# A change to a kernel

A Trainium2 kernel in raw Bass. Each change is traced through the code before it is run; then its result is given, and at the end why.

## The inputs

From the reference program:

~~~python
D_MODEL = 2048
BATCH = 1
SEQ = 128
DEPTH = 1
DEC_BATCH = 1
DEC_SEQ = 256
PAST_LEN = 128
GRID_W = 64
D_MIX = D_MODEL
GLA_WIDTH = D_MIX // 2
GLA_HEADS = 4
GLA_DV = GLA_WIDTH // GLA_HEADS
GLA_DK = GLA_DV // 2
GLA_KDIM = GLA_HEADS * GLA_DK
GLA_RANK = 16
GLA_TAU = 16.0
GLA_CHUNK = 64
HY_WIDTH = D_MIX - GLA_WIDTH
HY_ORDER = 2
HY_SHORT = 3
HY_BANDS = 16
HY_PE_DIM = 1 + 2 * HY_BANDS
HY_FILTER_HIDDEN = 64
HY_TARGET = 1e-2
HY_FAST_PCT = 0.3
HY_SLOW_PCT = 1.5
N_GROUPS = 4
EXP_PER_GROUP = 4
N_EXPERTS = N_GROUPS * EXP_PER_GROUP
TOP_K_IN_GROUP = 2
D_EXPERT = D_MODEL // 4
N_IN_COLS = 2 * GLA_KDIM + 2 * GLA_WIDTH + 2 * GLA_RANK + (HY_ORDER + 1) * HY_WIDTH
EPS = 1e-6
kernel_name = 'hybrid_gla_hyena_hmoe_diffusion_step'
~~~

The reference program's inputs, by name, type and shape:

~~~text
x_prompt: float32 [1, 128, 2048]
x_sample: float32 [1, 256, 2048]
c: float32 [1, 2048]
state_gla_fwd: float32 [1, 1, 4, 128, 256]
state_gla_bwd: float32 [1, 1, 4, 128, 256]
c_ctx: float32 [2048]
w_ada: float32 [1, 2048, 12288]
b_ada: float32 [1, 12288]
g_pre_mix: float32 [1, 2048]
g_post_mix: float32 [1, 2048]
g_pre_ffn: float32 [1, 2048]
g_post_ffn: float32 [1, 2048]
w_in: float32 [1, 2048, 6176]
w_dec_f: float32 [1, 16, 512]
b_dec_f: float32 [1, 512]
w_dec_b: float32 [1, 16, 512]
b_dec_b: float32 [1, 512]
g_gla: float32 [1, 256]
hy_conv_w: float32 [1, 3, 3072]
hy_conv_b: float32 [1, 3072]
hy_w1: float32 [1, 33, 64]
hy_b1: float32 [1, 64]
hy_w2: float32 [1, 64, 64]
hy_b2: float32 [1, 64]
hy_w3: float32 [1, 64, 4096]
hy_freq: float32 [1, 64]
hy_bias: float32 [1, 2, 1024]
g_hy: float32 [1, 1024]
w_out: float32 [1, 2048, 2048]
w_router_grp: float32 [1, 2048, 4]
b_router_grp: float32 [1, 4]
w_router_exp: float32 [1, 2048, 16]
b_router_exp: float32 [1, 16]
w_exp_gate: float32 [1, 16, 2048, 512]
w_exp_up: float32 [1, 16, 2048, 512]
w_exp_down: float32 [1, 16, 512, 2048]
~~~

## The kernel

This version passes the check below. Parts that the changes do not touch are left out, as marked.

~~~python
import math
from contextlib import ExitStack
import numpy as np
import concourse.bass as bass
from concourse import mybir
F32 = mybir.dt.float32
I32 = mybir.dt.int32
ALU = mybir.AluOpType
ACT = mybir.ActivationFunctionType
AX = mybir.AxisListType
P = 128
D = 2048
KT = D // P
SEQ, DEC = 128, 256
NT = (SEQ + DEC) // P
TOK = NT * P
COND = [0, 1, 1]
HEADS, DK, DV, CHUNK = 4, 128, 256, 64
NCH = TOK // CHUNK
# ... lines 20 to 25 left out
NG, EPG = 4, 4
NE = NG * EPG
# ... lines 28 to 34 left out
BLK = 64
MAXB = NE + (2 * TOK - 2) // BLK
# ... lines 37 to 51 left out
def shape_constants():
    ident = np.eye(P, dtype=np.float32)
    tri = np.triu(np.ones((P, P), np.float32), 1)
    sel = np.zeros((P, 2, P), np.float32)
    for j in range(4):
        for c in range(2):
            sel[32 * j + c, c] = 1
# ... lines 59 to 65 stand in the diff
    masks[:, 0] = same & (i[:, None] <= i[None, :])
    masks[:, 1] = same & (i[:, None] >= i[None, :])
    dft = np.zeros((P, len(FWD) + len(INV), P), np.float64)
    for s in SEQS:
        n = P * len(s["tiles"])
        for a, t in enumerate(s["tiles"]):
            taps = a * P + i
            for part, fn in (("re", np.cos), ("im", np.sin)):
                for b, r in enumerate(s[part]):
                    w = (b * P + i + 0.5) * np.pi / n
                    dft[:, FWD[t, r]] = fn(taps[:, None] * w[None, :])
                    dft[:, INV[r, t]] = fn(w[:, None] * taps[None, :]) / n
    pe, decay = np.zeros((PE_DIM, TOK), np.float32), np.zeros((P, NT, HYW), np.float32)
    bands = np.linspace(1e-4, BANDS - 1, BANDS, dtype=np.float32).astype(np.float64)
    rate = np.abs(np.linspace(math.log(1e-2) / 1.5, math.log(1e-2) / 0.3, HYW, dtype=np.float32))
    for s in SEQS:
        n = P * len(s["tiles"])
        for a, t in enumerate(s["tiles"]):
            taps = (a * P + i).astype(np.float64)
            ang = (2 * np.pi * taps / n)[:, None] * bands
            t01 = taps / (n - 1)
# ... lines 87 to 92 stand in the diff
    def op(self, ins, sem=None):
        sem = self.step if sem is None else sem
        ins.then_inc(sem, 1)
        self.n[sem.name] = self.n.get(sem.name, 0) + 1
        self.last = (sem, self.n[sem.name])
    def sync(self):
        self.e.wait_ge(*self.last)
# ... lines 100 to 103 left out
AT_MOD = AT_HT + KT * TOK
AT_GAIN = AT_MOD + 6 * NCOL
# ... lines 106 to 108 left out
def build(nc, T):
    ctx = ExitStack()
    with ctx:
        def sb(name, shape, dt=F32):
            return ctx.enter_context(nc.sbuf_tensor("s_" + name, shape, dt))
        sems = {}
        def S(name):
            if name not in sems:
                sems[name] = ctx.enter_context(nc.semaphore(name))
            return sems[name]
        mem = sb("mem", [P, MEM])
        ring_mem = mem[:, 0:AT_ARENA]
        arena = mem[:, AT_ARENA:AT_HT]
# ... lines 122 to 128 stand in the diff
        attm = sb("attm", [P, 2, 2, P])
        sT = sb("sT", [P, KT, 32])
        modT = sb("modT", [P, 2, 2, KT])
        colA = sb("colA", [P, 50])
        colB = sb("colB", [P, 96])
        hdn = sb("hdn", [HID, TOK])
        stat = sb("stat", [P, 64])
# ... lines 136 to 147 stand in the diff
            assert start + n <= ARENA, (start, n)
            v = arena[0:rows, start:start + n]
            if len(shape) == 1:
                return v
            names = "abcde"[:len(shape)]
            sizes = dict(zip(names, shape))
            return v.rearrange(f"p ({' '.join(names)}) -> p {' '.join(names)}", **sizes)
        x_sb = region(2 * MIX, NT, D)
        y_sb = region(3 * MIX, NT, D)
        h_tm = region(0, NT, D)
        w1s = region(24576, HID, rows=PE_DIM)
        w2s = region(24640, HID, rows=HID)
        pe_sb = region(24704, TOK, rows=PE_DIM)
        ftmp = region(25088, 2, TOK, rows=HID)
        rowsA = region(25856, P, rows=50)
        rowsB = region(25984, P, rows=96)
        wlr = region(21504, KT, 2 * RANK)
# ... lines 165 to 171 stand in the diff
        Pb = [region(MIX + 3072 * d, HEADS, TOK) for d in range(2)]
        Bb = [region(MIX + 1536 + 3072 * d, HEADS, TOK) for d in range(2)]
        ksT = [region(2 * MIX + 1536 * d, NT, HEADS * DK) for d in range(2)]
        vtm = region(2 * MIX + 3072, NT, HEADS * DV)
        gtm = region(3 * MIX, NT, HEADS * DV)
        Sst = region(21504, 2, 6, DV)
        zx = region(0, 3, NT, HALF)
        hyT = region(4608, 4, TOK)
        Gs = region(MIX, NROW, HALF)
        ff = region(MIX + 3072, NT, 2, HALF)
        fs = region(MIX + 6144, NT, HALF)
        Yb = region(MIX + 3072, NROW, HALF)
        tA = region(MIX + 6144, HALF)
        tB = region(MIX + 6144 + 512, HALF)
        dft = region(MIX + 7680, 20, P)
        decay = region(16384, NT, HALF)
        z2 = region(21504, NT, 2, HALF)
        w3 = region(24576, 2, HALF, rows=HID)
        biasr = region(25600, HALF)
        def at(start, *shape, rows=P):
            v = mem[0:rows, start:start + int(np.prod(shape))]
            names = "abc"[:len(shape)]
            return v.rearrange(f"p ({' '.join(names)}) -> p {' '.join(names)}", **dict(zip(names, shape)))
        wr = at(AT_GAIN, KT, 32)
        br = mem[:, AT_GAIN + 512:AT_GAIN + 512 + NG + NE]
        rt_at = [AT_GAIN + 544]
        rT = region(23040, TOK)
        def small(*shape):
            v = at(rt_at[0], *shape)
            rt_at[0] += int(np.prod(shape))
            assert rt_at[0] <= MEM
            return v
        r_log, r_ex, r_grp = small(NT, NG + NE), small(2, NT, 4), small(NT, 4)
# ... lines 205 to 212 stand in the diff
            return mem[:, MOE_SLOTS[i]:MOE_SLOTS[i] + SLOT].rearrange("p (k n) -> p k n", k=8 if j < 4 else 2)
        hgT = at(43008, KT, BLK)
        heT = at(43008 + KT * BLK, 4, BLK)
        hg = at(AT_MOD, D, rows=BLK)
        he = at(AT_MOD + D, DE, rows=BLK)
        sg = at(AT_GAIN + 512, DE, rows=BLK)
        ysl = at(AT_GAIN + 1024, 2, NCOL)
        yga = [[region((2 * t + r) * D, D) for r in range(2)] for t in range(NT)]
# ... lines 221 to 227 stand in the diff
        def nth_read(reader, key):
            names = used[uses[key][0]]
            return sum(reader in uses[k][1] for k in names[:uses[key][2]])
        def wait_read(eng, reader, key):
            eng.wait_ge(S(f"free_{reader}{uses[key][0]}"), nth_read(reader, key))
        def take(pe, bank, key, readers=("dve",)):
            assert key not in uses, key
            if used[bank]:
                for r in uses[used[bank][-1]][1]:
                    wait_read(pe, r, used[bank][-1])
            uses[key] = (bank, readers, len(used[bank]) + 1)
            used[bank].append(key)
        def filled(key):
            return S(f"full{uses[key][0]}")
        def read(eng, key):
            bank, _, nth = uses[key]
            eng.wait_ge(S(f"full{bank}"), nth)
            return bank
        def freed(reader, key):
            return S(f"free_{reader}{uses[key][0]}")
# ... lines 248 to 255 left out
        def slot_done(ins, key=None):
# ... lines 257 to 260 left out
            else:
                ins.then_inc(filled(key), 1)
                released.append((filled(key), uses[key][2]))
# ... lines 264 to 276 left out
        def _(pe):
            mm, tr = nc.tensor.matmul, nc.tensor.transpose
# ... lines 279 to 281 left out
            tr(ps[:, 5, 0:50], rowsA, ident[0:50, 0:50]).then_inc(filled("colA"), 1)
            pe.wait_ge(S("in_rowsB"), 32)
            take(pe, 4, "colB")
            tr(ps[:, 4, 0:96], rowsB, ident[0:96, 0:96]).then_inc(filled("colB"), 1)
            pe.wait_ge(S("in_mlp"), 16 * 6)
            take(pe, 3, "hid1")
            mm(ps[0:HID, 3, 0:TOK], w1s, pe_sb, start=True, stop=True).then_inc(filled("hid1"), 1)
            ada_at = [0]
            def ada_step():
# ... lines 291 to 293 left out
                for n in range(8):
# ... lines 295 to 300 left out
                    if k == KT - 1 and n == 3:
                        m.then_inc(filled(key), 1)
                slot_done(m, key if k == KT - 1 else None)
            def x_turn(kt):
# ... lines 305 to 307 left out
                m.then_inc(filled(f"xT{kt}"), 1)
            pe.wait_ge(S("sT_ready"), 2)
            for k in range(KT):
                ada_step()
                if k == KT - 8:
                    pe.wait_ge(S("hid_ready"), 1)
                    take(pe, 3, "hid2")
                    mm(ps[0:HID, 3, 0:TOK], w2s, ftmp[:, 1, :], start=True, stop=True).then_inc(filled("hid2"), 1)
# ... lines 316 to 319 left out
            def mod_columns(q, bank):
# ... lines 321 to 323 left out
                m.then_inc(filled(f"modT{q}"), 1)
# ... lines 325 to 328 left out
            def project(key, kind, w, col0, readers=("act",), ada=(0, 0), between=None,
                        banks=(0, 1, 2, 3)):
                n = 4 if kind == "fm" else NT
                for kh in range(2):
                    v = next_slot(pe, w_block(w, kh * 8 * P, col0))
                    for m_ in range(n):
# ... lines 335 to 347 left out
                        if kh == 1 and m_ < n - 1:
                            m.then_inc(filled(bk), 1)
# ... lines 350 to 361 left out
            m.then_inc(filled("lr"), 1)
            wait_read(pe, "act", "lr")
            pe.wait_ge(S("in_dec"), 128)
            for d in range(2):
                for h in range(HEADS):
                    take(pe, 4 + h % 2, f"la{d}{h}", ("act", "dve"))
                    mm(ps[:, 4 + h % 2, 0:TOK], wdec[:, d, h * DK:(h + 1) * DK], lrT,
                       start=True, stop=True).then_inc(filled(f"la{d}{h}"), 1)
# ... lines 370 to 372 left out
            for d in range(2):
                pe.wait_ge(S("ks_ready"), d + 1)
                for t in range(NT):
# ... lines 376 to 378 left out
                    m.then_inc(filled(f"ks{d}{t}"), 1)
            project("g0", "tm", w_in, COL_G, ada=(1, 2))
            project("g1", "tm", w_in, COL_G + NCOL, ada=(1, 2))
            def gla_updates(h):
                wait_read(pe, "act", "ks12")
                wait_read(pe, "act", "v1_2")
                for i in range(5):
                    for d in range(2):
# ... lines 387 to 391 left out
                        m.then_inc(filled(f"upd{h}{i}{d}"), 1)
            def gla_scores(h, t):
# ... lines 394 to 397 left out
                m.then_inc(filled(f"att{h}{t}"), 1)
            def gla_output(h, t):
# ... lines 400 to 413 left out
                m.then_inc(filled(f"o{h}{t}"), 1)
# ... lines 415 to 421 left out
            def hy_turn(hb, part):
                wait_read(pe, "dve", f"hy{hb}{part}_3")
                for t in range(NT):
# ... lines 425 to 428 left out
                    m.then_inc(filled(key), 1)
            def transform(src, rows, tiles, key, bank, readers):
# ... lines 431 to 434 left out
                m.then_inc(filled(key), 1)
            def filter_taps(ho):
# ... lines 437 to 439 left out
                for t in range(NT):
                    for d in range(2):
                        take(pe, 4 + d, f"f{ho}{t}{d}")
                        mm(ps[:, 4 + d, :], hdn[:, t * P:(t + 1) * P], w3[:, d, :], start=True,
                           stop=True).then_inc(filled(f"f{ho}{t}{d}"), 1)
            def filter_norms(ho):
                pe.wait_ge(S("absf_ready"), NT * (ho + 1))
                for s, q in enumerate(SEQS):
# ... lines 448 to 451 left out
                    m.then_inc(filled(f"norm{ho}{s}"), 1)
# ... lines 453 to 464 left out
            def long_conv(ho):
# ... lines 466 to 477 left out
                for s, q in enumerate(SEQS):
                    rows = q["re"] + q["im"]
                    pe.wait_ge(S("Y_ready"), 6 * ho + (2, 6)[s])
                    for t in q["tiles"]:
# ... lines 482 to 485 left out
                        m.then_inc(filled(f"c{ho}{t}"), 1)
# ... lines 487 to 500 left out
            for g in range(2):
                pe.wait_ge(*((S("ygla_ready"), NT * HEADS), (S("yhy_ready"), NT))[g])
                for kt in range(8):
# ... lines 504 to 508 left out
                    m.then_inc(filled(f"yT{g}{kt}"), 1)
# ... lines 510 to 517 left out
            for t in range(NT):
                pe.wait_ge(S("x2_scaled"), t + 1)
                for g in range(4):
                    key, bank = f"h2T{t}{g}", (0, 1, 2, 4)[g]
                    take(pe, bank, key, ("act" if g % 2 == 0 else "dve",))
                    for i in range(4):
                        kt = 4 * g + i
                        m = tr(ps[:, bank, i * P:(i + 1) * P], h_tm[:, t, kt * P:(kt + 1) * P], ident)
                    m.then_inc(filled(key), 1)
# ... lines 527 to 529 left out
            take(pe, 5, "routerT", ("act",))
            for k in range(KT):
                j = k % 4
                m = mm(ps[32 * j:32 * j + 32, 5, 0:TOK], wr[:, k, :], hT[:, k, :], start=(k < 4), stop=(k >= KT - 4),
                       skip_group_check=True)
            m.then_inc(filled("routerT"), 1)
            def turn_back(t):
                for g in range(4):
                    key, bank = f"h2{t}{g}", (0, 1, 2, 4)[g]
                    take(pe, bank, key, ("act",))
                    for i in range(4):
                        m = tr(ps[:, bank, i * P:(i + 1) * P], hT[:, 4 * g + i, t * P:(t + 1) * P], ident)
                    m.then_inc(filled(key), 1)
            turn_back(0)
            wait_read(pe, "act", "routerT")
            take(pe, 6, "router")
            for t in range(NT):
                m = mm(ps[:, 6, t * 32:t * 32 + 32], rT[:, t * P:(t + 1) * P], total, start=True, stop=True,
                       skip_group_check=True)
            m.then_inc(filled("router"), 1)
# ... lines 550 to 552 left out
            take(pe, 3, "rank")
            for t in range(NT):
                for s in range(t + 1):
                    mm(ps[:, 3, t * NE:(t + 1) * NE], tri if s == t else ones[:, :], r_pair[:, s, :], start=(s == 0),
                       stop=(s == t), skip_group_check=True)
            for s in range(NT):
                m = mm(ps[:, 3, NT * NE:(NT + 1) * NE], ones[:, :], r_pair[:, s, :], start=(s == 0),
                       stop=(s == NT - 1), skip_group_check=True)
            m.then_inc(filled("rank"), 1)
            def turn_rows():
                for i in range(2):
                    for q in range(8):
# ... lines 565 to 573 stand in the diff
            pe.wait_ge(S("x_gathered"), 16)
            turn_rows()
            def weights_in(e, j):
                i = LOADS_A_EXPERT * e + j
                pe.wait_ge(S(f"w{i % len(MOE_SLOTS)}"), 16 * (i // len(MOE_SLOTS) + 1))
            def expert_block(e, b):
                pe.wait_ge(S("he_ready"), b + 1)
                pe.wait_ge(S("x_turned"), b * 2 + 2)
                for kh in range(2):
                    for which in range(2):
                        weights_in(e, 2 * kh + which)
                    for k in range(8):
                        for which in range(2):
                            half = slice(BLK * which, BLK * (which + 1))
                            m = mm(ps[half, 0, :], hgT[:, kh * 8 + k, :], weights(e, 2 * kh + which)[:, k, :],
# ... lines 589 to 596 left out
                for q in range(4):
                    m = tr(ps[:, 1, q * BLK:(q + 1) * BLK], he[:, q:DE:4], ident[0:BLK, 0:BLK])
# ... lines 599 to 602 left out
                for kh in range(2):
                    weights_in(e, 4 + kh)
                    for k in range(2):
                        for n in range(4):
                            half = slice(BLK * (n % 2), BLK * (n % 2 + 1))
                            m = mm(ps[half, 4 + n // 2, :], heT[:, 2 * kh + k, :],
                                   weights(e, 4 + kh)[:, k, n * NCOL:(n + 1) * NCOL],
                                   start=(kh + k == 0), stop=(kh + k == 2), skip_group_check=True)
# ... lines 611 to 617 stand in the diff
            pe.wait_ge(S("y_read_act"), nblk + 1)
            pe.wait_ge(S("y_read_dve"), nblk + 1)
            pe.nop(nofuse=True)
            for c in range(2):
                for j in range(4):
                    key = f"gate1{j}{c}"
                    take(pe, 4 * c + j, key)
                    mm(ps[:, 4 * c + j, :], sel[32 * j:32 * j + 2, c, :], mod[32 * j:32 * j + 2, 5, :],
                       start=True, stop=True).then_inc(filled(key), 1)
        @block.sync
        def _(sp):
            sp.dma_start(rowsA[0:16, :], T["c_ctx"].rearrange("(k p) -> k p", p=P)).then_inc(S("in_rowsA"), 16)
            sp.dma_start(rowsA[16:32, :], T["c"][0].rearrange("(k p) -> k p", p=P)).then_inc(S("in_rowsA"), 16)
            sp.dma_start(rowsA[32:40, :], T["g_hy"][0].rearrange("(k p) -> k p", p=P)).then_inc(S("in_rowsA"), 16)
            sp.dma_start(rowsA[40:42, :], T["g_gla"][0].rearrange("(k p) -> k p", p=P)).then_inc(S("in_rowsA"), 16)
            sp.dma_start(rowsA[42:46, :], T["b_dec_f"][0].rearrange("(k p) -> k p", p=P)).then_inc(S("in_rowsA"), 16)
            sp.dma_start(rowsA[46:50, :], T["b_dec_b"][0].rearrange("(k p) -> k p", p=P)).then_inc(S("in_rowsA"), 16)
            sp.dma_start(base[:, :], T["k_base"]).then_inc(S("in_base"), 16)
            for i, src in enumerate(loads):
                if i >= RING:
                    sp.wait_ge(*released[i - RING])
# ... lines 639 to 641 left out
                sp.dma_start(v, src).then_inc(S(f"ring{i % RING}"), 16)
            wu, wg, wd = T["w_exp_up"][0], T["w_exp_gate"][0], T["w_exp_down"][0]
            def load_weights(e, j):
# ... lines 645 to 649 left out
                sp.dma_start(weights(e, j), w).then_inc(S(f"w{i}"), 16)
            for s in range(RING):
                sp.wait_ge(*released[max(i for i in range(len(loads)) if i % RING == s)])
                load_weights(0, s)
            wait_read(sp, "dve", "c32")
            load_weights(0, 3)
            sp.wait_ge(S("x2_ready"), NT)
            load_weights(0, 4)
            for t in range(NT):
                wait_read(sp, "act", f"h2{t}3")
                sp.dma_start(h_dram[t * P:(t + 1) * P, :], h_tm[:, t, :]).then_inc(S("h_stored"), 16)
            sp.wait_ge(filled("router"), uses["router"][2])
            load_weights(1, 1)
            load_weights(1, 2)
            sp.wait_ge(S("h_stored"), 16 * NT)
            load_weights(0, 5)
# ... lines 666 to 672 stand in the diff
                        sp.wait_ge(S(f"used{j}"), done + 1)
                        sp.nop(nofuse=True)
                        load_weights(*divmod(later, LOADS_A_EXPERT))
            for t in range(NT):
                sp.wait_ge(S("out_ready"), t + 1)
                sp.dma_start(out_rows[t], yga[t][0]).then_inc(S("out_done"), 16)
            sp.wait_ge(S("out_done"), 16 * NT)
        @block.gpsimd
        def _(pool):
            g = Engine(pool, S("pool_step"))
            g.op(nc.gpsimd.memset(sT[:, :, :], 0.0), S("sT_zero"))
            g.op(nc.gpsimd.memset(mod[:, :, :], 0.0), S("rows_zero"))
            g.op(nc.gpsimd.memset(gain[:, :, :], 0.0), S("rows_zero"))
            g.op(nc.gpsimd.memset(wdec, 0.0), S("wdec_zero"))
# ... lines 687 to 694 stand in the diff
            bias = T["b_ada"][0].rearrange("(q j n) -> j q n", j=4, n=NCOL)
            for c in range(2):
                pool.dma_start(mod[c:P:32, :, :], bias).then_inc(S("in_rows"), 16)
            for i, name in enumerate(("g_pre_mix", "g_post_mix", "g_pre_ffn", "g_post_ffn")):
# ... lines 699 to 702 left out
                           ).then_inc(S("in_lr"), 16)
            pool.wait_ge(S("wdec_zero"), 1)
            for j in range(4):
                r = 32 * j
# ... lines 707 to 719 stand in the diff
                for d, name in enumerate(("new_fwd", "new_bwd")):
                    pool.dma_start(T[name][0, 0, h], Sst[:, d, 1, :]).then_inc(S("state_out"), 16)
            for i in range(3):
                rows = slice((NE * BLK) + i * DEC, (NE * BLK) + (i + 1) * DEC)
                pool.dma_start(y_dram[rows, :], T["x_sample"][0]).then_inc(S("y_filled"), 16)
# ... lines 725 to 747 left out
            pool.dma_start(wr[:, :, 0:NG], wrg.rearrange("(k p) n -> p k n", p=P)).then_inc(S("in_router"), 16)
            pool.dma_start(wr[:, :, NG:NG + NE], wre.rearrange("(k p) n -> p k n", p=P)).then_inc(S("in_router"), 16)
            pool.dma_start(br[:, 0:NG], T["b_router_grp"].broadcast_to([P, NG])).then_inc(S("in_router"), 16)
            pool.dma_start(br[:, NG:NG + NE], T["b_router_exp"].broadcast_to([P, NE])).then_inc(S("in_router"), 16)
            for t in range(NT):
                pool.dma_start(x_sb[:, t, :], x_rows[t]).then_inc(S("in_x_again"), 16)
            pool.wait_ge(S("gate_rows"), 32)
            wait_read(pool, "act", "yT17")
# ... lines 756 to 779 stand in the diff
            for t in range(NT):
                for r in range(2):
                    pool.indirect_dma_start(out=yga[t][r], out_offset=None, in_=y_dram,
                                            in_offset=bass.IndirectOffsetOnAxis(ap=slot_i[:, r, t:t + 1], axis=0)
                                            ).then_inc(S(f"y_gathered{t}{r}"), 16)
        @block.scalar
        def _(act):
# ... lines 787 to 805 left out
            def squares(src, junk, col):
                a.sync()
                a.op(A(junk, src, ACT.Square, accum_out=stat[:, col:col + 1]))
# ... lines 809 to 819 left out
            def h_columns(name):
                for kt in range(KT):
                    b = read(act, f"{name}{kt}")
                    a.op(A(hT[:, kt, :], ps[:, b, 0:TOK], ACT.Copy), freed("act", f"{name}{kt}"))
# ... lines 824 to 899 left out
            def h_columns2(t):
                for g in (0, 2):
                    b = read(act, f"h2T{t}{g}")
                    for i in range(4):
                        kt = 4 * g + i
                        a.op(A(hT[:, kt, t * P:(t + 1) * P], ps[:, b, i * P:(i + 1) * P], ACT.Identity,
                               bias=modT[:, 0, COND[t], kt:kt + 1], scale=modT[:, 1, COND[t], kt:kt + 1]),
                             freed("act", f"h2T{t}{g}") if i == 3 else None)
# ... lines 908 to 915 left out
            for nb in range(4):
                for t in range(NT):
                    key = f"wo{nb}_{t}"
                    b = read(act, key)
# ... lines 920 to 923 left out
                    a.op(A(h_tm[:, t, nb * NCOL:(nb + 1) * NCOL], ps[:, b, :], ACT.Square,
                           accum_out=stat[:, c:c + 1]), freed("act", key))
# ... lines 926 to 929 left out
            b = read(act, "routerT")
            a.op(A(rT, ps[:, b, 0:TOK], ACT.Copy), freed("act", "routerT"))
            def h_rows(t):
                for g in range(4):
                    b = read(act, f"h2{t}{g}")
                    a.op(A(h_tm[:, t, g * NCOL:(g + 1) * NCOL], ps[:, b, :], ACT.Copy), freed("act", f"h2{t}{g}"))
            h_rows(0)
            act.wait_ge(S("exp_arg"), 1)
            a.op(A(r_ex.rearrange("p a t e -> p (a t e)"), r_ex.rearrange("p a t e -> p (a t e)"), ACT.Exp), S("exp_done"))
            h_rows(1)
            h_rows(2)
            def turned(value):
                for i in range(2):
                    act.wait_ge(S("x_turns"), value + i)
# ... lines 944 to 950 stand in the diff
            turned(2)
            with act.Fori(0, nblk) as b:
                act.wait_ge(S("used3"), b + 2)
                act.wait_ge(S("he_ready"), b + 1)
                A(sg, ps[BLK:2 * BLK, 0, :], ACT.Silu).then_inc(S("sg_ready"), 1)
# ... lines 956 to 961 left out
                rows = y_dram[bass.ds(b * BLK, BLK), :].rearrange("r (a c n) -> r a c n", a=2, c=2)
                for c in range(2):
                    act.dma_start(rows[:, :, c, :], ysl[c * BLK:(c + 1) * BLK, :, :]).then_inc(S("y_stored"), 16)
# ... lines 965 to 970 left out
        def _(dve):
# ... lines 972 to 980 left out
            b = read(dve, "colA")
            v.op(ve.tensor_copy(colA[:, :], ps[:, b, 0:50]), freed("dve", "colA"))
            b = read(dve, "colB")
            v.op(ve.tensor_copy(colB[:, :], ps[:, b, 0:96]), freed("dve", "colB"))
            def sine_argument(key, bcol):
                b = read(dve, key)
                u, n = ftmp[:, 0, :], ftmp[:, 1, :]
                v.op(ve.tensor_scalar(u, ps[0:HID, b, 0:TOK], fcol[:, bcol:bcol + 1], fcol[:, 2:3], ALU.add, ALU.mult),
                     freed("dve", key))
                v.sync()
                v.op(ve.tensor_scalar(n, u, 1 / (2 * math.pi), MAGIC, ALU.mult, ALU.add))
                v.sync()
                v.op(ve.tensor_scalar(n, n, MAGIC, None, ALU.subtract))
# ... lines 994 to 1043 left out
            for d in range(2):
# ... lines 1045 to 1052 left out
                v.op(ve.tensor_tensor(chunks(Tb[d]), last, chunks(Bb[d]), ALU.subtract), S("decay_sums"))
# ... lines 1054 to 1065 left out
            def state_updates(h):
                for i in range(5):
# ... lines 1068 to 1071 left out
                    for d in range(2):
                        c, old, new = SCAN[d][i]
                        key = f"upd{h}{i}{d}"
                        upd, sem = ps[:, read(dve, key), 0:DV], freed("dve", key)
                        if old is None:
                            v.op(ve.tensor_copy(Sst[:, d, new, :], upd), sem)
                        else:
                            v.op(ve.scalar_tensor_tensor(out=Sst[:, d, new, :], in0=Sst[:, d, old, :],
                                                         scalar=decs[:, d, h, c:c + 1], in1=upd, op0=ALU.mult,
                                                         op1=ALU.add), sem)
                    v.sync()
            def mask_scores(h, t):
                b = read(dve, f"att{h}{t}")
                for d in range(2):
                    v.op(ve.copy_predicated(attm[:, t % 2, d, :], masks[:, d, :], ps[:, b, d * P:(d + 1) * P]),
                         freed("dve", f"att{h}{t}") if d == 1 else None)
            def gate_output(h, t):
                b = read(dve, f"o{h}{t}")
                o = gtm[:, t, h * DV:(h + 1) * DV]
                v.op(ve.tensor_tensor(o, ps[:, b, 0:DV], o, ALU.mult), freed("dve", f"o{h}{t}"))
            def gla_head(h):
                state_updates(h)
                mask_scores(h, 0)
                for t in range(NT):
                    if t + 1 < NT:
# ... lines 1097 to 1103 stand in the diff
                    key, c = f"hy{hb}{part}_{m_}", part * 8 + hb * 4 + m_
                    b = read(dve, key)
                    wait_read(dve, "act", key)
                    u, y = ps[:, b, 0:TOK], hyT[:, m_, :]
                    uw = u[:, SEQ:TOK].rearrange("p (r s) -> p r s", s=CHUNK)
                    yw = y[:, SEQ:TOK].rearrange("p (r s) -> p r s", s=CHUNK)
                    for tap, w in ((0, colB[:, c:c + 1]), (2, colB[:, 48 + c:49 + c])):
                        to = lambda n: slice(1, n) if tap == 0 else slice(0, n - 1)
                        fr = lambda n: slice(0, n - 1) if tap == 0 else slice(1, n)
                        v.op(ve.scalar_tensor_tensor(out=y[:, to(SEQ)], in0=u[:, fr(SEQ)], scalar=w, in1=y[:, to(SEQ)],
                                                     op0=ALU.mult, op1=ALU.add))
                        v.op(ve.scalar_tensor_tensor(out=yw[:, :, to(CHUNK)], in0=uw[:, :, fr(CHUNK)], scalar=w,
                                                     in1=yw[:, :, to(CHUNK)], op0=ALU.mult, op1=ALU.add),
                             freed("dve", key) if tap == 2 else None)
                        if tap == 0:
                            v.sync()
            def filters(ho):
                dve.wait_ge(S("in_decay"), 16 * (ho // 2 + 1))
                for t in range(NT):
                    for d in range(2):
                        b = read(dve, f"f{ho}{t}{d}")
                        v.op(ve.tensor_tensor(ff[:, t, d, :], ps[:, b, :], decay[:, t, :], ALU.mult),
                             freed("dve", f"f{ho}{t}{d}"))
                for t in range(NT):
                    dve.wait_ge(S("abs_done"), 2 * (NT * ho + t + 1))
                    v.op(ve.tensor_tensor(fs[:, t, :], fs[:, t, :], Gs[:, t, :], ALU.add), S("absf_ready"))
                for s in range(2):
                    b = read(dve, f"norm{ho}{s}")
                    v.op(ve.reciprocal(Gs[:, 3 + s, :], ps[:, b, :]), freed("dve", f"norm{ho}{s}"))
# ... lines 1133 to 1141 left out
                for q in SEQS:
                    f0 = ff[0:1, q["tiles"][0], 0, :]
                    v.op(ve.tensor_tensor(f0, f0, biasr[0:1, :], ALU.add))
                v.sync()
                for t in range(NT):
                    v.op(ve.tensor_tensor(fs[:, t, :], ff[:, t, 0, :], ff[:, t, 1, :], ALU.add))
# ... lines 1148 to 1192 left out
            def h_columns2(t):
                for g in (1, 3):
                    b = read(dve, f"h2T{t}{g}")
                    for i in range(4):
                        kt = 4 * g + i
                        v.op(ve.tensor_scalar(hT[:, kt, t * P:(t + 1) * P], ps[:, b, i * P:(i + 1) * P],
                                              modT[:, 1, COND[t], kt:kt + 1], modT[:, 0, COND[t], kt:kt + 1],
                                              ALU.mult, ALU.add), freed("dve", f"h2T{t}{g}") if i == 3 else None)
            def norm_tile(t):
                wait_read(dve, "act", f"wo3_{t}")
                v.op(ve.tensor_reduce(stat[:, 24 + t:25 + t], stat[:, 36 + 4 * t:40 + 4 * t], AX.X, ALU.add),
# ... lines 1204 to 1207 left out
                v.op(ve.scalar_tensor_tensor(out=x_sb[:, t, :], in0=y_sb[:, t, :], scalar=stat[:, 24 + t:25 + t],
                                             in1=x_sb[:, t, :], op0=ALU.mult, op1=ALU.add), S("x2_ready"))
# ... lines 1210 to 1215 left out
            for nb in range(4):
                js = slice(nb * NCOL, (nb + 1) * NCOL)
                for t in range(NT):
                    b = read(dve, f"wo{nb}_{t}")
                    v.op(ve.tensor_tensor(y_sb[:, t, js], y_sb[:, t, js], ps[:, b, :], ALU.mult), freed("dve", f"wo{nb}_{t}"))
                    if nb == 3:
                        v.sync()
# ... lines 1223 to 1228 stand in the diff
            def step(ins, sem=None):
                v.op(ins, sem)
                v.sync()
# ... lines 1232 to 1240 stand in the diff
                step(ve.tensor_tensor(r_t4, r_t4, r_pri, ALU.mult))
                step(ve.tensor_reduce(r_t1, r_t4, AX.X, ALU.max))
                step(ve.tensor_tensor(out, r_t4, over(r_t1, 4), ALU.is_equal))
# ... lines 1244 to 1255 stand in the diff
            step(ve.tensor_reduce(r_pg, r_ex[:, 0], AX.X, ALU.add))
            step(ve.reciprocal(r_pg, r_pg))
            first_largest(r_ex[:, 1], r_oh[:, 0], r_top)
            step(ve.scalar_tensor_tensor(out=r_ex[:, 0], in0=r_oh[:, 0], scalar=-2.0, in1=r_ex[:, 1], op0=ALU.mult,
                                         op1=ALU.add))
            first_largest(r_ex[:, 0], r_oh[:, 1], r_m2)
            step(ve.tensor_tensor(r_t1, r_m2, r_top, ALU.add))
            step(ve.reciprocal(r_t1, r_t1))
            step(ve.tensor_tensor(r_pg, r_pg, r_t1, ALU.mult))
            step(ve.tensor_tensor(wpair[:, 0, :], r_pg, r_top, ALU.mult))
            step(ve.tensor_tensor(wpair[:, 1, :], r_pg, r_m2, ALU.mult))
            for r in range(2):
                for g in range(NG):
                    gg = r_grp[:, :, g:g + 1].to_broadcast([P, NT, EPG])
                    v.op(ve.tensor_tensor(r_one[:, r, :, g * EPG:(g + 1) * EPG], r_oh[:, r], gg, ALU.mult))
            v.sync()
# ... lines 1272 to 1301 stand in the diff
                dve.wait_ge(S("used3"), b + 2)
                dve.wait_ge(S("sg_ready"), b + 1)
                ve.tensor_tensor(he, sg, ps[0:BLK, 0, :], ALU.mult).then_inc(S("he_ready"), 1)
                dve.wait_ge(S("he_turns"), b + 1)
                ve.tensor_copy(heT.rearrange("p k s -> p (k s)"), ps[:, 1, 0:4 * BLK]).then_inc(S("he_turned"), 1)
# ... lines 1307 to 1309 left out
            dve.wait_ge(S("y_stored"), nblk * 32 + 1)
            dve.nop(nofuse=True)
            def combine(t):
# ... lines 1313 to 1317 left out
                v.op(ve.scalar_tensor_tensor(out=y0, in0=y1, scalar=wpair[:, 1, t:t + 1], in1=y0, op0=ALU.mult,
                                             op1=ALU.add), S("y_added"))
                v.sync()
                if t < 2:
                    for j in range(4):
                        read(dve, f"gate1{j}{t}")
                v.op(ve.tensor_tensor(y1.rearrange("p (j n) -> p j n", j=4), y0.rearrange("p (j n) -> p j n", j=4),
                                      ps[:, 4 * COND[t]:4 * COND[t] + 4, :], ALU.mult))
            def add_residual(t):
                inverse_roots(32 + t, 1)
                v.op(ve.scalar_tensor_tensor(out=yga[t][0], in0=yga[t][1], scalar=stat[:, 32 + t:33 + t],
                                             in1=x_sb[:, t, :], op0=ALU.mult, op1=ALU.add), S("out_ready"))
# ... lines 1330 to 1353 left out
~~~

## The check

Each version is built for the chip and then run in the instruction-level simulator with its race detector on. The run must end, and the outputs must be finite and agree with the reference within bounds. A version can fail by a data race, a semaphore race, a deadlock, NaN or inf, wrong values, a read of memory that it has not written, or a refusal by the build. The simulator fills memory that was never written with NaN and refuses most reads of bytes that still belong to an earlier tile. The race detector takes semaphore waits and drains, with what follows from them, as order. Queue order serves between TensorE's matmuls and transposes, except in the row-tile case below; on another engine it does not order a compute instruction's write after an earlier compute instruction's read, whatever the distance. It also counts as data races, when nothing orders them, two engines on one PSUM bank and 32-partition quadrant, reads included; two matmuls from different row tiles of one tiling mode into one bank and quadrant; and two Pool instructions in which different Q7 cores both read or both write the same 16 partitions, the cores being counted from each operand's start partition. A wait on an engine's compute instruction covers its earlier compute instructions. Most reads of SBUF or PSUM bytes last written under another tensor's name are refused, padding included.

## Change 1, to the kernel above

~~~diff
--- before.py
+++ after.py
@@ -59,7 +59,11 @@
     total = np.zeros((P, 32), np.float32)
     for j in range(4):
         total[32 * j + np.arange(NG + NE), np.arange(NG + NE)] = 1
-    base = np.concatenate([ident, tri, sel.reshape(P, 2 * P), total], 1)
+    rows = np.concatenate([np.arange(BLK) - BLK, BLK * np.arange(MAXB + 2), BLK * np.arange(TOK // BLK) + 0.5,
+                           np.full(MAXB + 1, TOK / P)])
+    rows[BLK + MAXB + 2] = -0.5
+    tokens = np.arange(P)[:, None] + P * np.arange(NT)[None, :] - TOK
+    base = np.concatenate([ident, tri, sel.reshape(P, 2 * P), total, np.tile(rows, (P, 1)), tokens], 1).astype(np.float32)
     masks = np.zeros((P, 2, P), np.int32)
     i = np.arange(P)
     same = (i[:, None] // CHUNK) == (i[None, :] // CHUNK)
@@ -87,6 +91,7 @@
             pe[:, t * P:(t + 1) * P] = np.concatenate([t01[:, None], np.cos(ang), -np.sin(ang)], 1).T
             decay[:, t] = np.exp(-t01[:, None] * rate.astype(np.float64))
     return dict(k_base=base, k_masks=masks, k_dft=dft.astype(np.float32).reshape(P, -1), k_pe=pe, k_decay=decay)
+N_ROWS = BLK + MAXB + 2 + TOK // BLK + MAXB + 1
 class Engine:
     def __init__(self, eng, step_sem):
         self.e, self.step, self.n, self.last = eng, step_sem, {}, None
@@ -122,7 +127,7 @@
         hT = mem[:, AT_HT:AT_MOD].rearrange("p (k t) -> p k t", k=KT)
         mod = mem[:, AT_MOD:AT_GAIN].rearrange("p (q n) -> p q n", q=6)
         gain = mem[:, AT_GAIN:MEM].rearrange("p (q n) -> p q n", q=4)
-        base = sb("base", [P, 4 * P + 32])
+        base = sb("base", [P, 4 * P + 32 + N_ROWS + NT])
         masks = sb("masks", [P, 2, P], I32)
         ones = sb("ones", [P, P])
         reset = sb("reset", [P, TOK])
@@ -136,12 +141,18 @@
         decs = sb("decs", [P, 2, HEADS, NCH])
         slot_i = sb("slot_i", [P, 2, NT], I32)
         wpair = sb("wpair", [P, 2, NT])
-        tok_i = sb("tok_i", [P, NT], I32)
-        tab_i = sb("tab_i", [P, MAXB + 2 + NE], I32)
-        idx_i = sb("idx_i", [BLK, 1], I32)
+        tab_i = sb("tab_i", [P, NE], I32)
+        idx_i = sb("idx_i", [BLK, MAXB + 1], I32)
+        idx_now = sb("idx_now", [BLK, 1], I32)
         ident, tri = base[:, 0:P], base[:, P:2 * P]
         sel = base[:, 2 * P:4 * P].rearrange("p (c m) -> p c m", c=2)
         total = base[:, 4 * P:4 * P + 32]
+        at_row = 4 * P + 32
+        pos_row = base[:, at_row:at_row + BLK]
+        blk_row = base[:, at_row + BLK:at_row + BLK + MAXB + 2]
+        over_row = base[:, at_row + BLK + MAXB + 2:at_row + BLK + MAXB + 2 + TOK // BLK]
+        none_row = base[:, at_row + N_ROWS - MAXB - 1:at_row + N_ROWS]
+        tok_less = base[:, at_row + N_ROWS:at_row + N_ROWS + NT]
         ps = ctx.enter_context(nc.psum_tensor("ps", [P, 8, NCOL], F32))
         def region(start, *shape, rows=P):
             n = int(np.prod(shape))
@@ -165,7 +176,6 @@
         wdec = region(22016, 2, NCOL)
         lrT = region(23040, TOK)
         fcol = region(23424, 4, rows=HID)
-        zero_i = region(23428, P, rows=(MAXB + 1) * BLK // P).bitcast(I32)
         qf = region(0, HEADS, TOK)
         kf = region(1536, HEADS, TOK)
         Tb = [region(3072 + 1536 * d, HEADS, TOK) for d in range(2)]
@@ -205,8 +215,11 @@
         r_t4, r_pri, r_oh = small(NT, 4), small(NT, 4), small(2, NT, 4)
         r_top, r_t1, r_pg, r_m2 = small(NT), small(NT), small(NT), small(NT)
         r_one, r_pair, r_slot = small(2, NT, NE), small(NT, NE), small(NT, NE)
-        r_nb, r_end, r_first, r_tab = small(NE), small(NE), small(NE), small(MAXB + 2 + NE)
-        r_cmp = small(MAXB, NE)
+        r_nb, r_end, r_first, r_cmp = small(NE), small(NE), small(NE), small(NE, TOK // BLK)
+        r_sl, r_n, r_pos = small(2 * NT), small(2 * NT), small(2 * NT)
+        r_step, r_blk, r_tok = small(2 * NT, MAXB + 2), small(2 * NT, MAXB + 1), small(2 * NT, BLK)
+        r_sel = at(rt_at[0], NT, EPG * NG)
+        small(NT * EPG * NG)
         junk = region(25600, DV)
         def weights(e, j):
             i = (LOADS_A_EXPERT * e + j) % len(MOE_SLOTS)
@@ -221,7 +234,6 @@
         h_dram = nc.dram_tensor("h_rows", [TOK, D], F32).ap()
         y_dram = nc.dram_tensor("y_slots", [NE * BLK + 3 * DEC, D], F32).ap()
         gate_dram = nc.dram_tensor("gate_rows", [2, D], F32).ap()
-        tok_dram = nc.dram_tensor("tok_of_slot", [(MAXB + 1) * BLK, 1], I32).ap()
         x_rows = [T["x_prompt"][0], T["x_sample"][0, 0:P], T["x_sample"][0, P:2 * P]]
         out_rows = [T["y_prompt"][0], T["y_sample"][0, 0:P], T["y_sample"][0, P:2 * P]]
         uses, used = {}, {b: [] for b in range(8)}
@@ -565,9 +577,15 @@
                         k = 8 * i + q
                         m = tr(ps[:, 2 + i, q * BLK:(q + 1) * BLK], hg[:, k:D:KT], ident[0:BLK, 0:BLK])
                     m.then_inc(S("x_turns"), 1)
+            pe.wait_ge(S("slots_ready"), 1)
+            take(pe, 7, "index")
+            mm(ps[0:BLK, 7, 0:MAXB + 1], ones[:, 0:BLK], none_row, start=True, stop=False)
+            for i in range(2 * NT):
+                m = mm(ps[0:BLK, 7, 0:MAXB + 1], r_tok[:, i, :], r_blk[:, i, :], start=False, stop=(i == 2 * NT - 1))
+            m.then_inc(filled("index"), 1)
             wait_read(pe, "act", "h223")
             pe.wait_ge(S("tables_ready"), 1)
-            nblk = pe.value_load(tab_i[0:1, MAXB:MAXB + 1], min_val=NE, max_val=MAXB)
+            nblk = pe.value_load(tab_i[0:1, NE - 1:NE], min_val=NE, max_val=MAXB)
             for j in range(LOADS_A_EXPERT):
                 pe.sem_inc(S(f"used{j}"), 1)
             pe.sem_inc(S("x_turns"), 1)
@@ -611,7 +629,7 @@
                     m.then_inc(S(f"used{4 + kh}"), 1)
             first = 0
             for e in range(NE):
-                end = pe.value_load(tab_i[0:1, MAXB + 2 + e:MAXB + 3 + e], min_val=1, max_val=MAXB)
+                end = pe.value_load(tab_i[0:1, e:e + 1], min_val=1, max_val=MAXB)
                 with pe.Fori(first, end) as b:
                     expert_block(e, b)
                 first = end
@@ -666,7 +684,7 @@
             load_weights(1, 0)
             sp.wait_ge(S("tables_ready"), 1)
             for e in range(NE):
-                done = sp.value_load(tab_i[0:1, MAXB + 2 + e:MAXB + 3 + e], min_val=1, max_val=MAXB)
+                done = sp.value_load(tab_i[0:1, e:e + 1], min_val=1, max_val=MAXB)
                 for j in range(LOADS_A_EXPERT):
                     later = LOADS_A_EXPERT * e + j + len(MOE_SLOTS)
                     if later < LOADS_A_EXPERT * NE:
@@ -687,8 +705,6 @@
             g.op(nc.gpsimd.memset(ones[:, :], 1.0))
             g.op(nc.gpsimd.memset(attm[:, :, :, :], 0.0))
             g.op(nc.gpsimd.memset(reset[:, :], 1.0))
-            g.op(nc.gpsimd.memset(zero_i, TOK))
-            g.op(nc.gpsimd.iota(tok_i[:, :], [[P, NT]], base=0, channel_multiplier=1))
             g.sync()
             g.op(nc.gpsimd.memset(reset[:, :].rearrange("p (c s) -> p c s", s=CHUNK)[:, :, 0:1], 0.0), S("pool_const"))
             pool.wait_ge(S("rows_zero"), 2)
@@ -707,13 +723,11 @@
                 pool.dma_start(wdec[r:r + RANK, 0, :], T["w_dec_f"][0]).then_inc(S("in_dec"), 16)
                 pool.dma_start(wdec[r + RANK:r + 2 * RANK, 1, :], T["w_dec_b"][0]).then_inc(S("in_dec"), 16)
             pool.dma_start(masks[:, :, :], T["k_masks"]).then_inc(S("in_masks"), 16)
-            pool.dma_start(tok_dram.rearrange("(a b) c -> a (b c)", b=P), zero_i).then_inc(S("tok_zero"), 16)
             for h in range(HEADS):
                 if h == 0:
                     pool.wait_ge(S("ks_ready"), 2)
                 else:
                     wait_read(pool, "dve", f"o{h - 1}2")
-                pool.wait_ge(S("tok_zero"), 16)
                 for d, name in enumerate(("state_gla_fwd", "state_gla_bwd")):
                     pool.dma_start(Sst[:, d, 2, :], T[name][0, 0, h]).then_inc(S("in_s0"), 16)
                 wait_read(pool, "dve", f"upd{h}11")
@@ -756,24 +770,18 @@
             for t in range(NT):
                 pool.dma_start(y_sb[:, t, :], gate_dram[COND[t]:COND[t] + 1, :].broadcast_to([P, D])
                                ).then_inc(S("in_gate"), 16)
-            pool.wait_ge(S("slots_ready"), 1)
-            for r in range(2):
-                for t in range(NT):
-                    pool.indirect_dma_start(
-                        out=tok_dram, out_offset=bass.IndirectOffsetOnAxis(ap=slot_i[:, r, t:t + 1], axis=0),
-                        in_=tok_i[:, t:t + 1], in_offset=None).then_inc(S("tok_set"), 16)
-            pool.wait_ge(S("tok_set"), 16 * 2 * NT)
             pool.wait_ge(S("h_stored"), 16 * NT)
             pool.wait_ge(S("tables_ready"), 1)
-            nblk = pool.value_load(tab_i[0:1, MAXB:MAXB + 1], min_val=NE, max_val=MAXB)
+            wait_read(pool, "dve", "index")
+            nblk = pool.value_load(tab_i[0:1, NE - 1:NE], min_val=NE, max_val=MAXB)
             with pool.Fori(0, nblk + 1) as b:
                 pool.wait_ge(S("x_turns"), b * 2 + 1)
                 pool.nop(nofuse=True)
-                pool.dma_start(idx_i[:, :], tok_dram[bass.ds(b * BLK, BLK), :]).then_inc(S("idx_in"), 16)
-                pool.wait_ge(S("idx_in"), b * 16 + 16)
+                nc.gpsimd.tensor_copy(idx_now[:, :], idx_i[:, bass.ds(b, 1)]).then_inc(S("idx_in"), 1)
+                pool.wait_ge(S("idx_in"), b + 1)
                 pool.nop(nofuse=True)
                 pool.indirect_dma_start(out=hg, out_offset=None, in_=h_dram,
-                                        in_offset=bass.IndirectOffsetOnAxis(ap=idx_i[:, :], axis=0),
+                                        in_offset=bass.IndirectOffsetOnAxis(ap=idx_now[:, :], axis=0),
                                         bounds_check=TOK - 1, oob_is_err=False).then_inc(S("x_gathered"), 16)
             pool.wait_ge(S("y_stored"), nblk * 32 + 1)
             pool.nop(nofuse=True)
@@ -944,7 +952,7 @@
                     A(hgT[:, 8 * i:8 * i + 8, :].rearrange("p k s -> p (k s)"), ps[:, 2 + i, :],
                       ACT.Copy).then_inc(S("x_turned"), 1)
             act.wait_ge(S("tables_ready"), 1)
-            nblk = act.value_load(tab_i[0:1, MAXB:MAXB + 1], min_val=NE, max_val=MAXB)
+            nblk = act.value_load(tab_i[0:1, NE - 1:NE], min_val=NE, max_val=MAXB)
             act.wait_ge(S("y_filled"), 16 * 3)
             act.sem_inc(S("y_read_act"), 1)
             act.sem_inc(S("y_stored"), 1)
@@ -1097,7 +1105,6 @@
                         mask_scores(h, t + 1)
                     gate_output(h, t)
             dve.wait_ge(S("in_masks"), 16)
-            dve.wait_ge(S("tok_zero"), 16)
             wait_read(dve, "act", "g1_2")
             def short_conv(hb, part):
                 for m_ in range(4):
@@ -1223,6 +1230,8 @@
                         norm_tile(t)
             h_columns2(1)
             h_columns2(2)
+            for i in range(4):
+                v.op(ve.memset(r_pri[:, :, i:i + 1], float(4 - i)))
             b = read(dve, "router")
             lg = ps[:, b, 0:NT * 32].rearrange("p (t e) -> p t e", e=32)[:, :, 0:NG + NE]
             dve.wait_ge(S("in_router"), 64)
@@ -1232,9 +1241,6 @@
             def over(x, n):
                 return x.unsqueeze(2).to_broadcast([P, NT, n])
             step(ve.tensor_tensor(r_log, lg, br.unsqueeze(1).to_broadcast([P, NT, NG + NE]), ALU.add), freed("dve", "router"))
-            for i in range(4):
-                v.op(ve.memset(r_pri[:, :, i:i + 1], float(4 - i)))
-            v.sync()
             def first_largest(x, out, top):
                 step(ve.tensor_reduce(top, x, AX.X, ALU.max))
                 step(ve.tensor_tensor(r_t4, x, over(top, 4), ALU.is_equal))
@@ -1244,12 +1250,13 @@
             glog, elog = r_log[:, :, 0:NG], r_log[:, :, NG:NG + NE]
             first_largest(glog, r_grp, r_top)
             step(ve.tensor_tensor(r_ex[:, 0], glog, over(r_top, 4), ALU.subtract))
-            for g in range(NG):
-                e4 = elog[:, :, g * EPG:(g + 1) * EPG]
-                gg = r_grp[:, :, g:g + 1].to_broadcast([P, NT, EPG])
-                step(ve.tensor_tensor(r_t4 if g else r_ex[:, 1], e4, gg, ALU.mult))
-                if g:
-                    step(ve.tensor_tensor(r_ex[:, 1], r_ex[:, 1], r_t4, ALU.add))
+            for t in range(NT):
+                v.op(ve.tensor_tensor(r_sel[:, t, :].rearrange("p (e g) -> p e g", g=NG),
+                                      elog[:, t, :].rearrange("p (g e) -> p e g", g=NG),
+                                      r_grp[:, t, :].unsqueeze(1).to_broadcast([P, EPG, NG]), ALU.mult))
+            v.sync()
+            step(ve.tensor_reduce(r_ex[:, 1].rearrange("p t e -> p (t e)"), r_sel.rearrange("p t (e g) -> p (t e) g", g=NG),
+                                  AX.X, ALU.add))
             step(ve.tensor_reduce(r_top, r_ex[:, 1], AX.X, ALU.max))
             step(ve.tensor_tensor(r_ex[:, 1], r_ex[:, 1], over(r_top, 4), ALU.subtract), S("exp_arg"))
             dve.wait_ge(S("exp_done"), 1)
@@ -1272,30 +1279,33 @@
             step(ve.tensor_tensor(r_pair, r_one[:, 0], r_one[:, 1], ALU.add), S("pairs_ready"))
             b = read(dve, "rank")
             count = ps[:, b, NT * NE:(NT + 1) * NE]
-            step(ve.tensor_scalar(r_nb, count, BLK + 0.5, 1.0, ALU.is_gt, ALU.add))
-            for n in range(2, TOK // BLK):
-                step(ve.scalar_tensor_tensor(out=r_nb, in0=count, scalar=n * BLK + 0.5, in1=r_nb, op0=ALU.is_gt,
-                                             op1=ALU.add))
+            step(ve.tensor_tensor(r_cmp, count.unsqueeze(2).to_broadcast([P, NE, TOK // BLK]),
+                                  over_row.unsqueeze(1).to_broadcast([P, NE, TOK // BLK]), ALU.is_gt))
+            step(ve.tensor_reduce(r_nb, r_cmp, AX.X, ALU.add))
             step(ve.tensor_tensor_scan(r_end, ones[:, 0:NE], r_nb, 0.0, ALU.mult, ALU.add))
             step(ve.tensor_tensor(r_first, r_end, r_nb, ALU.subtract))
-            step(ve.tensor_scalar(r_first, r_first, float(BLK), None, ALU.mult))
             rank = ps[:, b, 0:NT * NE].rearrange("p (t e) -> p t e", e=NE)
-            step(ve.tensor_tensor(r_slot, rank, r_first.unsqueeze(1).to_broadcast([P, NT, NE]), ALU.add),
-                 freed("dve", "rank"))
+            step(ve.scalar_tensor_tensor(out=r_slot, in0=r_first.unsqueeze(1).to_broadcast([P, NT, NE]), scalar=float(BLK),
+                                         in1=rank, op0=ALU.mult, op1=ALU.add), freed("dve", "rank"))
             for r in range(2):
-                step(ve.tensor_tensor(r_one[:, r], r_one[:, r], r_slot, ALU.mult))
-                step(ve.tensor_reduce(r_t1, r_one[:, r], AX.X, ALU.add))
-                step(ve.tensor_copy(slot_i[:, r, :], r_t1), S("slots_ready") if r else None)
-            for n in range(MAXB):
-                v.op(ve.tensor_scalar(r_cmp[:, n, :], r_end, float(n), None, ALU.is_le, ALU.add, accum_out=r_tab[:, n:n + 1]))
-            step(ve.tensor_copy(r_tab[:, MAXB:MAXB + 1], r_end[:, NE - 1:NE]))
-            v.op(ve.tensor_copy(r_tab[:, MAXB + 2:MAXB + 2 + NE], r_end))
-            v.op(ve.tensor_scalar(r_tab[:, MAXB + 1:MAXB + 2], r_end[:, NE - 1:NE], -1.0, float(MAXB + 1), ALU.mult,
-                                  ALU.add))
-            step(ve.tensor_scalar(r_tab[:, 0:MAXB], r_tab[:, 0:MAXB], float(NE - 1), None, ALU.min))
-            v.op(ve.tensor_copy(tab_i[:, :], r_tab), S("tables_ready"))
+                v.op(ve.tensor_tensor(r_one[:, r], r_one[:, r], r_slot, ALU.mult))
+            v.sync()
+            step(ve.tensor_reduce(r_sl, r_one.rearrange("p r t e -> p (r t) e"), AX.X, ALU.add))
+            for i in range(2 * NT):
+                v.op(ve.tensor_scalar(r_step[:, i, :], blk_row, r_sl[:, i:i + 1], None, ALU.is_le, ALU.add,
+                                      accum_out=r_n[:, i:i + 1]))
+            v.sync()
+            v.op(ve.tensor_tensor(r_blk, r_step[:, :, 0:MAXB + 1], r_step[:, :, 1:MAXB + 2], ALU.subtract))
+            step(ve.scalar_tensor_tensor(out=r_pos, in0=r_n, scalar=-float(BLK), in1=r_sl, op0=ALU.mult, op1=ALU.add))
+            for i in range(2 * NT):
+                v.op(ve.tensor_scalar(r_tok[:, i, :], pos_row, r_pos[:, i:i + 1], tok_less[:, i % NT:i % NT + 1],
+                                      ALU.is_equal, ALU.mult), S("slots_ready") if i == 2 * NT - 1 else None)
+            v.op(ve.tensor_copy(tab_i[:, :], r_end), S("tables_ready"))
+            v.op(ve.tensor_copy(slot_i.rearrange("p r t -> p (r t)"), r_sl))
+            b = read(dve, "index")
+            v.op(ve.tensor_copy(idx_i[:, :], ps[0:BLK, b, 0:MAXB + 1]), freed("dve", "index"))
             dve.wait_ge(S("tables_ready"), 1)
-            nblk = dve.value_load(tab_i[0:1, MAXB:MAXB + 1], min_val=NE, max_val=MAXB)
+            nblk = dve.value_load(tab_i[0:1, NE - 1:NE], min_val=NE, max_val=MAXB)
             for name in ("he_ready", "he_turned", "y_read_dve"):
                 dve.sem_inc(S(name), 1)
             with dve.Fori(0, nblk) as b:
~~~

### Trace

1. Hunks in order.
   - `shape_constants`: `rows` (127 values) and `tokens` (3 columns) join `k_base`.
   - `N_ROWS` is defined, and `base` widens to 544+127+3 = 674 columns.
   - `tok_i` goes, `tab_i` shrinks to [P,16], `idx_i` becomes [64,28], `idx_now` is new, and five views of `base` appear.
   - `zero_i` and `tok_dram` go. The `small` scratch is laid out anew.
   - PE: seven matmuls into bank 7 under key "index". `tab_i` columns are renumbered on PE, SP, Pool, ACT and DVE.
   - Pool: memset, iota, `tok_zero`, scatter and `tok_set` go. The loop copies a column of `idx_i` to `idx_now`, and `idx_in` counts by 1.
   - DVE: the `tok_zero` wait goes, the `r_pri` memsets move up, expert logits go through `r_sel`, and block counts, slots and index factors are rewritten.

2. Constants. MAXB = 16 + 766//64 = 27. `rows` has 64+29+6+28 = 127 entries, equal to `N_ROWS` = 64+29+6+28. `over_row` starts at 93, the entry set to -0.5, so it reads -0.5, 64.5, ..., 320.5. `none_row` starts at 127-28 = 99, after 64+29+6. `tok_less` is the last three columns. All slices agree.

3. Scratch size. Up to `r_slot`: 60+24+12+12+12+24+12+96+48+48 = 348. `r_nb`, `r_end` and `r_first` bring 396, `r_cmp` 492, `r_sl`/`r_n`/`r_pos` 510, `r_step` (6·29) 684, `r_blk` (6·28) 852, `r_tok` (6·64) 1236, `r_sel` 1284. 544+1284 = 1828 of the 2048 columns of `gain`, so `assert rt_at[0] <= MEM` holds.

4. SBUF space. With the ends 26112 for the arena and three ring slots of 4096 (the lines fixing these are left out), `mem` would be 12288+26112+6144+3072+2048 = 49664 words = 198656 B. The others in the new version: base 2696, masks 1024, ones 512, reset 1536, attm 2048, sT 2048, modT 256, colA 200, colB 384, hdn 1536, stat 256, decs 192, slot_i 24, wpair 24, tab_i 64, idx_i 112, idx_now 4, in all 12916. The total is 211572 B. The Trainium skill's SBUF page gives about 208 KiB usable, 212992 B. About 1.4 KiB would remain, subject to the unseen constants; growth is about 0.5 KiB.

5. Does the new scratch hit live data? Columns 1536 to 1828 of `gain` hold its fourth row set. `ysl` already takes 1024 to 2048 later, so these bytes die before the experts. The lines reading `gain` are left out. The router weights overwrite other parts of it before the router, and the new writes are DVE writes after the whole `wo` phase. No printed line reads `gain` later.

6. Group selection. `r_sel[:, t]` is viewed e outer, g inner; `elog[:, t]` is permuted to e, g; `r_grp[:, t]` becomes [P,4,4] with g innermost. The reduce reads (t e)=12 by g=4 (strides 16 and 4 merge) and writes 12 contiguous values of `r_ex[:, 1]`. One g is nonzero, so the value equals the old sum. `v.sync()` stands between.

7. `r_pri` memsets lose their own `v.sync()`. Is the first use ordered? `step(... r_log ...)` follows on the same engine and waits on its own completion, which covers earlier instructions. Closed by that step.

8. Block counts. For count 0: only -0.5 is passed, giving 1. For count 65: -0.5 and 64.5, giving 2. For 384: all six, giving 6. The old formula gives 1, 2, 6. `r_cmp` [P,16,6] reads one PSUM input, `count`, with an SBUF second input, which is legal.

9. Slots. `r_slot` = 64·`r_first` + rank, with `freed("dve","rank")` once. Both products precede `v.sync()`; the reduce gives six values in order i = 3r+t. For slot 0: `blk_row <= 0` is one hit, n=1, pos = -64, and `r_blk` is 1 at 0. For slot 130: hits 0, 64, 128, n=3, pos = -62, row 2 of block 2. A slot in block 26 gives n=27, with `r_blk` 1 at 26. Column 27 is never hit.

10. Is the main output of the accumulating `tensor_scalar` usable? Earlier code used only the accumulator; here `r_step` matters too. The operation is `is_le` with second scalar None, and the sum counted hits, which fits a main output of 0 and 1. The Trainium skill does not say how None affects the stream. This remains a small uncertainty, not a shown fault.

11. Matmuls. The first has `start=True` and yields 128·3 = 384 in all [64,28] entries. The six others add (token-384) where position and block match, so a filled slot becomes its token and an empty one stays 384. `i % NT` picks the right tile. The values are small integers. K is 128 and M is 64, all one group in bank 7, so no second `start` intervenes.

12. Ordering of the factors. PE waits `slots_ready` ≥ 1, raised by the last `r_tok` write; its completion covers `r_blk`. `base` came by DMA, and DVE is behind PE's transposes with `ident`, whose wait is among left-out lines. `ones` is long written.

13. Bank 7. `take(pe, 7, "index")` waits for the prior reader. Expert blocks use banks 0, 1, 2, 3, 4, 5. The later `gate1` take with 4·1+3 = 7 waits for the DVE read of "index". Nothing collides.

14. Deadlock? DVE raises `slots_ready`, then queues the `tab_i` and `slot_i` copies, then waits for full7. PE reaches the index matmuls right after "rank", which DVE already consumed. PE's later waits on h223 and `tables_ready` stand after them. No cycle.

15. Removed waits. `tok_zero` guarded `zero_i` bytes at 23428, inside `Sst`; writer and DMA are both gone. The Pool wait on `slots_ready` had ordered `slot_i`. Its copy now stands after `tables_ready`, so is the final gather ordered? `wait_read(pool, "dve", "index")` waits on the `idx_i` copy, issued later on DVE, and so covers `slot_i`.

16. Pool loop. At b=0, `x_turns` ≥ 1 comes from PE's `sem_inc`; the copy raises `idx_in` to 1 and the wait is 1. At b=1, `x_turns` ≥ 3 needs both turns of block 0, which followed `x_gathered` 16, so the gather has finished reading `idx_now` before the overwrite. At b=nblk ≤ 27, `bass.ds(b,1)` stays inside 28 columns, and all 384s are skipped by `bounds_check`. The Pool copy is SBUF to SBUF, partitions 0 to 63, each Q7 core on its own share, and the wait serves the indirect DMA.

17. Scratch against expert buffers. `sg` (512 to 1024) covers `r_end`; ACT has waited for `tables_ready`, raised by the copy that reads it. `ysl` covers `r_sl`, `r_blk` and `r_tok`; it is filled only after expert matmuls, behind the index matmuls on PE and behind the DVE `he` completion. The order holds.

18. `tab_i` users: nblk is read from column 15, the inclusive total, and ends from columns 0 to 15. Bounds are 16 to 27 and 1 to 27, as before. `slot_i.rearrange` merges six contiguous values.

19. Weighing. No certain fault appears. The riskiest access is the Pool overwrite of `idx_now` against the earlier gather, closed by `pool.wait_ge(S("x_turns"), b * 2 + 1)`. Residual doubt lies in the SBUF margin, the dynamic Pool copy and the main output of the accumulating compare. The forecast is a pass.

Verdict before the run: it passes the check (chance of passing: 81 in 100).

### Result

The version passed the check.

## Why change 1 passed

A near version deadlocked:

~~~text
DeadlockException: Deadlock detected!
simulate(): machine quiescent with 13 timeline(s) still parked — deadlock:
  The program has branches, so an instruction said to be still to come may never run.
  Core 0: PE is stuck at I-4367 (Matmult, kernel.py:643): free_dve7 (Sem126) is 5 and must be >= 6. Everything found on this core that adds to it has run; DVE I-6671 (TensorTensor, kernel.py:1227) is the last in program order.
[cut]
~~~

From that version to this one:

~~~diff
--- before.py
+++ after.py
@@ -773,5 +773,5 @@
             pool.wait_ge(S("h_stored"), 16 * NT)
             pool.wait_ge(S("tables_ready"), 1)
-            pool.wait_ge(S("index_ready"), 1)
+            wait_read(pool, "dve", "index")
             nblk = pool.value_load(tab_i[0:1, NE - 1:NE], min_val=NE, max_val=MAXB)
             with pool.Fori(0, nblk + 1) as b:
@@ -1304,5 +1304,5 @@
             v.op(ve.tensor_copy(slot_i.rearrange("p r t -> p (r t)"), r_sl))
             b = read(dve, "index")
-            v.op(ve.tensor_copy(idx_i[:, :], ps[0:BLK, b, 0:MAXB + 1]), S("index_ready"))
+            v.op(ve.tensor_copy(idx_i[:, :], ps[0:BLK, b, 0:MAXB + 1]), freed("dve", "index"))
             dve.wait_ge(S("tables_ready"), 1)
             nblk = dve.value_load(tab_i[0:1, NE - 1:NE], min_val=NE, max_val=MAXB)
~~~

The place most easily broken is the accounting of bank 7. `take(pe, 7, "index")` enters the key in `used[7]` with the default reader "dve". The next `take` on that bank, `gate1` with j = 3 and c = 1 (4·1+3 = 7), therefore waits on `free_dve7` for a count that includes a read of "index". That count is computed from the takes, not from the increments actually issued. The rule is the code's own: `take`, `nth_read` and `freed`.

`v.op(ve.tensor_copy(idx_i[:, :], ps[0:BLK, b, 0:MAXB + 1]), freed("dve", "index"))` supplies that increment. The near version sent the same copy's increment to `S("index_ready")`. Pool could still pass, but `free_dve7` stayed one short: "free_dve7 (Sem126) is 5 and must be >= 6", with everything that adds to it already run. The parked Matmult is likely the bank 7 `gate1` one, since no other printed later use takes that bank.

The same increment now also serves Pool. `wait_read(pool, "dve", "index")` covers the copy into `idx_i` and, because a wait on a compute instruction covers its engine's earlier compute instructions, the preceding `slot_i` copy used by the final gathers. In the loop, `pool.wait_ge(S("x_turns"), b * 2 + 1)` keeps `idx_now` from being overwritten before the previous gather ends.

On a chip. No chip run of this version is shown, and a pass in the simulator leaves that open.

The trace in hindsight. The forecast was right. Step 13 decided it: the `gate1` take on bank 7 waits for the DVE read of "index", which is the wait the near version left at 5 of 6. Step 15 adds that the same increment orders `idx_i` and `slot_i` for Pool. The recounted scratch end (1828 of 2048), the 127 row constants and the 211572 bytes hold. The pass settles the doubt of step 10 about the accumulating compare's main output and the space margin of step 4, and in the simulator the dynamic Pool copy. Steps 4, 5 and 12 leaned on left-out lines: the ring constants, the readers of `gain`, and the wait on `base`.

To carry over. When a new PSUM use is entered in a bank's ledger that computes wait counts, check that its reader increments that bank's own free semaphore, and look at the next take of the bank, however much later it comes. A private semaphore for another consumer does not replace that increment.
